# A change to a kernel

A Trainium2 kernel in raw Bass. Each change is traced through the code before it is run; then its result is given, and at the end why.

## The inputs

From the reference program:

~~~python
D_MODEL = 1024
BATCH = 1
SEQ = 256
DEPTH = 4
N_MIXERS = 3
HEAD_DIM = 64
RMS_EPS = 1e-6
SWA_Q_HEADS = D_MODEL // HEAD_DIM
SWA_KV_HEADS = SWA_Q_HEADS // 4
SWA_WINDOW = 128
ROPE_THETA = 150000.0
GLA_HEADS = 4
GLA_DK = D_MODEL // 2
GLA_DV = D_MODEL
GLA_RANK = 16
GLA_TAU = 16.0
GLA_CHUNK = 64
FOX_HEADS = D_MODEL // HEAD_DIM
FOX_BLOCK = 128
D_FF = -(-8 * D_MODEL // (3 * 256)) * 256
DEPTH_2 = 1
MIX_WIDTH = D_MODEL
WIDTH_A = MIX_WIDTH // 2
WIDTH_B = MIX_WIDTH - WIDTH_A
N_HEADS_A = WIDTH_A // HEAD_DIM
DIFF_V_DIM = 2 * HEAD_DIM
N_HEADS_B = WIDTH_B // DIFF_V_DIM
DILATED_PATTERNS = ((128, 1), (512, 4), (2048, 16))
D_FF_2 = 2816
CONV_WIDTH = 3
NUM_BUCKETS = 32
MAX_DISTANCE = 2048
N_BIAS_HEADS = N_HEADS_A + N_HEADS_B
Q_BLOCK = 128
EPS = 1e-6
NEG = -1e30
PROJ_WIDTH = 3 * WIDTH_A + 2 * N_HEADS_B * 2 * HEAD_DIM + WIDTH_B
_drawn_inputs = setup_inputs
def setup_inputs(seed=0):
    out = dict(first_inputs(seed))
    for name, value in second_inputs(seed + 1).items():
        if name != "x":
            out[name + "_2"] = value
    return out
def setup_inputs(seed=0):
    import zlib
    import numpy as np
    out = dict(_drawn_inputs(seed))
    spreads = {}
    factors = {'swa_sinks': 8.0,
     'gla_b_gate': 5.493,
     'gla_head_norm': 4.97,
     'q_norm_a_2': 8.0,
     'k_norm_a_2': 8.0,
     'q_norm_b_2': 6.807,
     'k_norm_b_2': 6.977,
     'lambda_q1_2': 3.159,
     'lambda_k1_2': 2.955,
     'lambda_q2_2': 16.102,
     'lambda_k2_2': 13.156,
     'conv_b_2': 5.098}
    for name, (base, spread) in spreads.items():
        noise = np.random.default_rng([zlib.crc32(name.encode()), seed]).standard_normal(out[name].shape)
        drawn = base * np.exp(spread * noise) if base else spread * noise
        out[name] = __import__('jax').numpy.asarray(drawn.astype(out[name].dtype))
    for name, factor in factors.items():
        out[name] = (out[name] * factor).astype(out[name].dtype)
    return out
~~~

## The kernel

This version passes the check below. Parts that the changes do not touch are left out, as marked.

~~~python
from contextlib import ExitStack
import math
import numpy as np
import concourse.bass as bass
from concourse import mybir
F32 = mybir.dt.float32
F32R = mybir.dt.float32r
BF16 = mybir.dt.bfloat16
ACT = mybir.ActivationFunctionType
ALU = mybir.AluOpType
AXX = mybir.AxisListType.X
P = 128
D = 1024
S = 256
C = D // P
FF = 2816
STEPS = FF // 256
UC = 256
UNIT = 2048
RAW = 6
CV = 3
ADA_UNITS = 12
EPS = 1e-6
NEG = -1.0e30
HD = 64
DK = 128
TAU = 16.0
SUB = 16
# ... lines 29 to 31 left out
IN_UNITS = {"swa": 6, "gla": 12, "fox": 12, "b2": 12}
OUT_UNITS = 4
FFN_UNITS = 3 * STEPS
# ... lines 35 to 42 left out
PAR_AT, PAR_N = columns([("c", 16), ("ada_b", 48 * 5), ("gain", 8 * 11), ("conv", 16 * STEPS), ("qkn", 4),
                         ("subln", 1), ("bgate", 4), ("hnorm", 2), ("lam", 4), ("sinks", 32), ("bf", 1),
                         ("rel", 12), ("gateup", 512)])
class Plan:
    def __init__(self, kinds):
        self.kinds = kinds
        self.n = len(kinds)
        self.uin, self.uout, self.uffn = [], [], []
        u = 0
# ... lines 52 to 66 stand in the diff
        for on_pool in self.pool_unit:
            p += on_pool
            v += not on_pool
            self.vec_count.append(v)
            self.pool_count.append(p)
        self.norm = []
        n = 0
        self.final_norm = None
        for k in kinds:
            if k == "b2":
                self.final_norm = n
                n += 1
# ... lines 79 to 86 stand in the diff
    if kind == "gla":
        return []
    out = []
# ... lines 90 to 94 left out
def program(nc, weights, ada, x_in, cst_in, par_in, w16_in, onehot_in, scratch, out, kinds=KINDS):
    plan = Plan(kinds)
# ... lines 97 to 99 left out
    with ctx:
        def sb(name, shape, dt=F32):
            return ctx.enter_context(nc.sbuf_tensor(name, shape, dt))
        def sem(name):
            return ctx.enter_context(nc.semaphore(name))
        raw = sb("raw", [P, RAW, UNIT])
# ... lines 106 to 108 left out
        acc = sb("acc", [P, 2, 512])
        X = sb("X", [P, C, S])
        XN = sb("XN", [P, C, S])
        hhi = sb("hhi", [P, C, S], F32R)
        hlo = sb("hlo", [P, C, S], F32R)
        QT = sb("QT", [P, 8, S])
        KT = sb("KT", [P, 8, S])
        SCR = sb("SCR", [P, 6, 512])
# ... lines 117 to 119 left out
        PAR = sb("PAR", [P, PAR_N])
        w16hi = sb("w16hi", [P, 2, P], F32R)
        w16lo = sb("w16lo", [P, 2, P], F32R)
        RB = sb("RB", [P, 2, S])
        MOD = sb("MOD", [P, 2, 48])
        AFF = sb("AFF", [P, 2, C])
# ... lines 126 to 136 left out
        zeros = sb("zeros", [16, 512], BF16)
        LC = sb("LC", [16, 3, S])
        V = XN[:].rearrange("p c s -> p (c s)").rearrange("p (t n) -> p t n", t=2)
# ... lines 140 to 145 stand in the diff
            return PAR[:, PAR_AT[name] + a:PAR_AT[name] + a + n]
        ident, ones = cst("ident", P), cst("ones", P)
        def two(ap):
            return ap.rearrange("p (a b) -> p a b", a=2)
        def bc(ap, n):
            return ap.unsqueeze(1).to_broadcast([P, n, ap.shape[1]])
        par_in_s, cst_in_s, x_in_s, w16_in_s, oh_in_s = (sem(n) for n in ("par_loaded", "cst_loaded", "x_loaded", "w16_loaded", "onehot_loaded"))
# ... lines 153 to 158 stand in the diff
        ev_act, ev_vec = sem("projection_read_act"), sem("projection_read_vec")
        aux_in, aux_pe, aux_roots, aux_done = sem("aux_squares"), sem("aux_product"), sem("aux_roots"), sem("aux_done")
        small_pe = sem("narrow_projection")
        lc_done = sem("log_forget_ready")
        lc_act = sem("log_forget_act")
        s_ready, s_masked, st_max, att_exp, att_den = (sem(n) for n in ("scores_ready", "scores_masked", "max_ready", "exp_ready", "den_ready"))
        p_norm, p_comb, pt_ready, pt_read, pv_done = (sem(n) for n in ("probs_normalised", "probs_combined", "probs_transposed", "probs_copied", "pv_ready"))
        o_hi, o_lo = sem("out_hi"), sem("out_lo")
        d_sq, d_sum, d_root, d_o = sem("diff_squares"), sem("diff_sums"), sem("diff_roots"), sem("diff_out32")
        sg_done, a32_done, ahi_done, alo_done = sem("silu_gate"), sem("act_product"), sem("act_hi"), sem("act_lo")
        cv_act, cv_vec = sem("conv_centre"), sem("conv_sides")
        g_act, g_vec, g_pe, g_kt = sem("gla_act"), sem("gla_vec"), sem("gla_pe"), sem("gla_keys_copied")
        vec_link, act_link = sem("vec_link"), sem("act_link")
        pro_act, pro_vec, pro_pe = sem("prologue_act"), sem("prologue_vec"), sem("prologue_pe")
        bias_out = [sem(f"bias_stored{i}") for i in range(2)]
        bias_in = [sem(f"bias_loaded{i}") for i in range(2)]
        bias_add = sem("bias_counted")
        out_s = sem("stored")
# ... lines 177 to 358 left out
        def gla_pe(pe, narrow):
# ... lines 360 to 376 left out
            for h in range(4):
                pe.wait_ge(g_vec, gv[f"kf{h}"])
                for c in range(4):
                    for b in range(4):
                        r = 64 * (c % 2)
                        col = P * h + 64 * (c // 2) + SUB * b
# ... lines 383 to 410 left out
        def _(sp):
            def load_unit(u, add=0, more=0):
                s_ = u % RAW
                loop = not isinstance(add, int)
                src = weights[bass.ds(sp.snap(u + more) if loop else u, 1)].rearrange("a p n -> p (a n)")
                if u >= RAW:
                    if plan.pool_unit[u - RAW]:
                        need = plan.pool_count[u - RAW] + 2 * add
                        sp.wait_ge(lo_pool, sp.snap(need) if loop else need)
                    else:
                        need = plan.vec_count[u - RAW] + 4 * add
                        sp.wait_ge(lo_vec, sp.snap(need) if loop else need)
# ... lines 423 to 431 stand in the diff
                        sp.wait_ge(ada_acc, sp.snap(need) if loop else need)
                    if loop:
# ... lines 434 to 456 stand in the diff
                        if i == 3:
                            load_ada(ADA_UNITS * l + 11)
                f = plan.uffn[l]
                for u in range(9 if l == 0 else plan.uout[l], f):
# ... lines 461 to 466 stand in the diff
                    sp.wait_ge(g_vec, len(GV))
                with sp.Fori(0, 5) as i:
                    for st in range(2):
                        for j in range(3):
                            load_unit(f + 2 + 3 * st + j, add=i, more=6 * i)
# ... lines 472 to 477 left out
            sp.wait_ge(x_ready, 8 * plan.norms)
            sp.dma_start(out, X[:]).then_inc(out_s, 16)
            sp.wait_ge(out_s, 16)
        @block.gpsimd
        def _(pool):
            def lo(u, add=0):
                if not plan.pool_unit[u]:
                    return
                pool.wait_ge(hi_done, u + 1 + 6 * add)
                pool.tensor_tensor(wlo[:, u % CV, :], raw[:, u % RAW, :], whi[:, u % CV, :].bitcast(F32), ALU.subtract).then_inc(lo_pool, 1)
# ... lines 488 to 496 left out
            for l, kind in enumerate(kinds):
                for i in range(IN_UNITS[kind]):
                    lo(plan.uin[l] + i + 2)
                if kind == "b2":
                    def bias_load(g):
# ... lines 502 to 510 left out
                        for qt in range(2):
                            src = bass.AP(tensor=scratch.tensor, offset=h0 * P * 512 + P - 1 + P * (1 - qt),
                                          ap=[[511, P], [P * 512, nh], [1, S]])
                            dst = adar[:, g % 2, :].rearrange("p (h t s) -> p h t s", h=4, t=2)[:, 0:nh, qt, :]
# ... lines 515 to 553 left out
        def _(act):
# ... lines 555 to 559 left out
            def hi(u, add=0):
                act.wait_ge(raw_in[u % RAW], 16 * (u // RAW + 1) + 16 * add)
                if u >= CV:
                    act.wait_ge(pe_unit, u - CV + 1 + 6 * add)
                act.activation(whi[:, u % CV, :], raw[:, u % RAW, :], ACT.Copy).then_inc(hi_done, 1)
            def softmax_set():
                act.preload_act_table_set("natural_log_exp_and_others")
# ... lines 567 to 573 stand in the diff
                    else:
                        act.wait_ge(x_ready, 8 * (n - 1) + 2 * q + 2)
                    act.activation(XN[:, 2 * q:2 * q + 2, :], X[:, 2 * q:2 * q + 2, :], ACT.Square).then_inc(norm_sq, 1)
# ... lines 577 to 586 stand in the diff
            act.activation(w16hi[:].rearrange("p a b -> p (a b)"), SCR[:, 4, 0:2 * P], ACT.Copy).then_inc(pro_act, 1)
            softmax_set()
            if has_b2:
                for h in range(12):
# ... lines 591 to 593 left out
                    act.activation(SCR[:, h % 2, :], bank[h % 2][:], ACT.Copy).then_inc(pro_act, 1)
# ... lines 595 to 599 left out
            hi(0)
            hi(1)
            for l, kind in enumerate(kinds):
# ... lines 603 to 609 stand in the diff
                    a = aux0[l] + aux.index(i)
                    if a >= 2:
                        act.wait_ge(aux_done, a - 1)
                    act.wait_ge(pe_unit, u0 + i + 1)
                    src = bank[IB[i % 4]][:]
                    act.activation(SCR[:, a % 2, :], src, ACT.Copy if kind == "swa" else ACT.Square).then_inc(aux_in if kind == "b2" else ev_act, 1)
# ... lines 616 to 621 left out
                for i in range(IN_UNITS[kind]):
# ... lines 623 to 625 left out
                    else:
                        act.wait_ge(pe_unit, u0 + i + 1)
                        src = bank[IB[i % 4]][:]
                        if kind == "swa":
                            dst, fn, sc = V[:, :, 0:UC], ACT.Copy, 1.0
                        elif kind == "b2":
                            dst, fn, sc = V[:, :, UC * {4: 0, 5: 1, 10: 2, 11: 3}[i]:][:, :, 0:UC], ACT.Copy, 1.0
                        elif kind == "gla":
                            if i < 4:
                                dst, fn, sc = QT[:, 2 * i:2 * i + 2, :], ACT.Copy, float(DK) ** -0.5 if i < 2 else 1.0
                            elif i < 8:
                                dst, fn, sc = V[:, :, UC * (i - 4):UC * (i - 3)], ACT.Copy, 1.0
                            else:
                                dst, fn, sc = KT[:, 2 * (i - 8):2 * (i - 8) + 2, :], ACT.Silu, 1.0
                        else:
                            if i < 8:
                                dst, fn, sc = (QT if i < 4 else KT)[:, 2 * (i % 4):2 * (i % 4) + 2, :], ACT.Copy, 1.0
                            else:
                                dst, fn, sc = V[:, :, UC * (i - 8):UC * (i - 7)], ACT.Copy, 1.0
# ... lines 645 to 659 left out
                for it in range(n + 5):
# ... lines 661 to 672 left out
                    if 0 <= j < n:
# ... lines 674 to 679 left out
                        act.activation(pt[J % 2][:, 0:w], bank[4 + J % 2][:, 0:w], ACT.Copy).then_inc(pt_read, 1)
                    j = it - 3
                    if 0 <= j < n and j % 2 == 1:
                        g, qt, nk, diff = jobs[l][j]
                        if not diff:
                            act.wait_ge(pv_done, j0 + j + 1)
                            act.activation(hhi[:, g, :], bank[6 + g % 2][:, 0:S], ACT.Copy).then_inc(o_hi, 1)
                        else:
# ... lines 688 to 691 left out
                            root(RB[:, 0, :], RB[:, 1, :], bank[6 + g % 2][:, S:2 * S], P, epsd).then_inc(d_root, 1)
                            act.wait_ge(d_o, k + 1)
# ... lines 694 to 700 stand in the diff
                    if kind == "b2":
                        for h in range(2):
                            act.wait_ge(pe_unit, (f if s_ == 0 else f + 2 + 3 * (s_ - 1)) + h + 1 + 6 * add)
                            if not (first and s_ == 0):
                                act.wait_ge(a32_done, STEPS * l + s_ + 2 * add)
                            for t in range(2):
                                w = PAR_AT["conv"] + 16 * s_ + 8 * h + 4 * t
                                dst = SCR[:, h, 256 * t:256 * t + 256]
# ... lines 709 to 712 left out
                        src = SCR[:, 0, :]
                    else:
                        act.wait_ge(pe_unit, (f if s_ == 0 else f + 2 + 3 * (s_ - 1)) + 1 + 6 * add)
                        if not (first and s_ == 0):
                            act.wait_ge(a32_done, STEPS * l + s_ + 2 * add)
                        src = bank[0][:]
                    act.activation(SCR[:, 2, :], src, ACT.Silu).then_inc(sg_done, 1)
                def ffn_hi(s_, add=0):
                    act.wait_ge(a32_done, STEPS * l + s_ + 1 + 2 * add)
# ... lines 722 to 737 left out
        def _(v):
# ... lines 739 to 743 left out
            def lo(u, add=0):
                if plan.pool_unit[u]:
                    return
                v.wait_ge(hi_done, u + 1 + 6 * add)
                v.tensor_tensor(wlo[:, u % CV, :], raw[:, u % RAW, :], whi[:, u % CV, :].bitcast(F32), ALU.subtract).then_inc(lo_vec, 1)
            def ada_sum(a, h, par_, blk, first=False):
                v.wait_ge(ada_in[h], 16 * a + 16)
                dst = acc[:, par_, :]
                for k in range(4):
                    w = adar[:, h, 512 * k:512 * k + 512]
                    cc = CC[:, 8 * blk + 4 * h + k:8 * blk + 4 * h + k + 1]
                    if h == 0 and k == 0:
                        if not first:
                            v.wait_ge(ada_t, a - 1)
                        v.tensor_scalar(dst, w, cc, None, ALU.mult).then_inc(ada_acc, 1)
# ... lines 759 to 808 stand in the diff
            v.wait_ge(cst_in_s, 16)
            link(v.tensor_scalar(nsink[:], par("sinks", 32), -1.0, None, ALU.mult))
            link(v.tensor_scalar(sublns[:], par("subln", 1), 1.0 - LAMBDA_INIT, None, ALU.mult))
            lq = par("lam", 4).rearrange("p (a b) -> p a b", b=2)
            v.tensor_tensor(lam[:, 0:2], lq[:, :, 0], lq[:, :, 1], ALU.mult).then_inc(pro_vec, 1)
# ... lines 814 to 825 stand in the diff
                link(v.tensor_scalar(lam[:, 5:6], lam[:, 4:5], -LAMBDA_INIT, None, ALU.add))
                link(v.tensor_scalar(lam[:, 4:5], lam[:, 5:6], -1.0, 1.0, ALU.mult, ALU.max))
                link(v.tensor_tensor(lam[:, 4:5], lam[:, 4:5], lam[:, 5:6], ALU.max))
                link(v.reciprocal(lam[:, 6:7], lam[:, 4:5]))
                link(v.tensor_tensor(lam[:, 7:8], lam[:, 6:7], lam[:, 5:6], ALU.mult))
                link(v.tensor_scalar(epsd[:], lam[:, 6:7], lam[:, 6:7], EPS, ALU.mult, ALU.mult))
                link(v.tensor_scalar(epsd[:], epsd[:], 1e-36, None, ALU.max))
            for l, kind in enumerate(kinds):
                if kind == "b2":
                    norm(plan.final_norm)
                if l == 0:
                    v.wait_ge(x_in_s, 16)
                affine(l, 0)
                norm(plan.norm[l], l, 0)
                u0 = plan.uin[l]
                aux = aux_units.get(kind, [])
                def aux_read(i):
                    k = aux.index(i)
                    a = aux0[l] + k
                    if kind == "swa":
# ... lines 846 to 853 left out
                        else:
                            for kv in range(4):
                                src = slice(64 * (kv % 2), 64 * (kv % 2) + 64)
# ... lines 857 to 861 left out
                    else:
                        v.wait_ge(aux_roots, a - aux0[l] + 1)
                        dst = QT if i in (0, 1, 6, 7) else KT
                        t0 = {0: 0, 1: 2, 2: 0, 3: 2, 6: 4, 7: 6, 8: 4, 9: 6}[i]
                        gcol = (0 if i in (0, 1) else 1 if i in (2, 3) else 2 if i in (6, 7) else 3)
                        v.scalar_tensor_tensor(out=dst[:, t0:t0 + 2, :].rearrange("p a b -> p (a b)"), in0=bank[IB[i % 4]][:], scalar=par("qkn", 1, gcol),
                                               in1=SCR[:, 3 + a % 2, :], op0=ALU.mult, op1=ALU.mult).then_inc(aux_done, 1)
# ... lines 869 to 883 stand in the diff
                        ada_read(ADA_UNITS * l + 11)
                    if i - 1 in aux:
                        aux_read(i - 1)
                if kind == "fox":
                    v.wait_ge(small_pe, 1)
                    v.tensor_scalar(LC[:, 0, :], bank[2][0:16, 0:S], par("bf", 1)[0:16], None, ALU.add).then_inc(lc_done, 1)
                    v.wait_ge(lc_act, 1)
                    link(v.scalar_tensor_tensor(out=LC[:, 0, :], in0=LC[:, 0, :], scalar=0.0, in1=LC[:, 1, :], op0=ALU.min, op1=ALU.subtract))
                    link(v.tensor_tensor_scan(LC[:, 1, :], ones[0:16, 0:1].to_broadcast([16, S]), LC[:, 0, :], 0.0, ALU.mult, ALU.add))
                    v.tensor_scalar(LC[:, 2, :], LC[:, 1, :], -8.0, None, ALU.mult)
                    v.tensor_scalar(LC[:, 0, :], LC[:, 1, :], 8.0, None, ALU.mult).then_inc(lc_done, 1)
                if kind == "gla":
                    gla_vec(v)
# ... lines 897 to 902 stand in the diff
                        v.wait_ge(s_ready, J + 1)
                        if it >= 3:
# ... lines 905 to 919 left out
                        v.scalar_tensor_tensor(out=t, in0=PS[:, 2 * (J % 2):2 * (J % 2) + 2, 0:nk], scalar=HD ** -0.5, in1=mask,
                                               op0=ALU.mult, op1=ALU.add).then_inc(s_masked, 1)
# ... lines 922 to 932 left out
                    if 0 <= j < n:
# ... lines 934 to 941 left out
                        else:
# ... lines 943 to 946 left out
                            v.scalar_tensor_tensor(out=t[:, 0, :], in0=t[:, 1, :], scalar=rd[:, 1:2], in1=t[:, 0, :], op0=ALU.mult, op1=ALU.add).then_inc(p_comb, 1)
                            v.wait_ge(p_comb, comb_of[l, j])
                    j = it - 3
                    if 0 <= j < n and j % 2 == 1:
                        g, qt, nk, diff = jobs[l][j]
                        o = 8 * l + g
                        if not diff:
                            v.wait_ge(o_hi, o + 1)
                            v.tensor_tensor(hlo[:, g, :], bank[6 + g % 2][:, 0:S], hhi[:, g, :].bitcast(F32), ALU.subtract).then_inc(o_lo, 1)
                        else:
                            k = g - 4
                            v.wait_ge(d_root, k + 1)
                            if k:
                                v.wait_ge(o_lo, o)
                            v.scalar_tensor_tensor(out=SCR[:, 5, S:2 * S], in0=bank[6 + g % 2][:, 0:S], scalar=sublns[:, 0:1], in1=RB[:, 1, :],
                                                   op0=ALU.mult, op1=ALU.mult).then_inc(d_o, 1)
# ... lines 963 to 974 stand in the diff
                                               op0=ALU.mult, op1=ALU.add).then_inc(x_ready, 1)
                affine(l, 1)
                norm(plan.norm[l] + 1, l, 1)
                f = plan.uffn[l]
                more = l + 1 < L
                a0 = ADA_UNITS * (l + 1)
                def ffn_act(s_, add=0):
                    if kind == "b2":
                        for h in range(2):
# ... lines 984 to 987 left out
                            for tap in range(2):
                                for t in range(2):
                                    w = PAR_AT["conv"] + 16 * s_ + 8 * h + 4 * t + (0 if tap == 0 else 2) + 32 * add
                                    src = b[:, t, 0:S - 1] if tap == 0 else b[:, t, 1:S]
                                    dst = d[:, t, 1:S] if tap == 0 else d[:, t, 0:S - 1]
# ... lines 993 to 1001 left out
                    if not (isinstance(add, int) and s_ == 0):
                        v.wait_ge(alo_done, STEPS * l + s_ + 2 * add)
                    v.tensor_tensor(SCR[:, 3, :], val, SCR[:, 2, :], ALU.mult).then_inc(a32_done, 1)
# ... lines 1005 to 1010 left out
                with v.Fori(0, 5) as i:
                    for st in range(2):
# ... lines 1013 to 1016 left out
                        if more:
                            ada_sum(a0 + 1 + st + 2 * i, 1, (a0 + 1 + st) % 2, blk_of(l + 1))
                        ffn_act(1 + st, add=i)
                        lo(f + 6 + 3 * st, add=i)
                        if more:
                            ada_reduce(a0 + st + 2 * i, (l + 1) % 2, 4 * st + 8 * i, 48 * (l + 1) + 4 * st + 8 * i)
# ... lines 1023 to 1030 stand in the diff
        def _(pe):
            def split_product(o, w, h, first, last):
                for n_, (a, b) in enumerate(((0, 0), (0, 1), (1, 0))):
                    m = pe.matmul(o, w(a), h(b), start=first and n_ == 0, stop=last and n_ == 2, skip_group_check=True)
                return m
            def unit_ready(u, add=0):
                wait_split(pe, u, 4 * add, 2 * add)
# ... lines 1038 to 1050 stand in the diff
                                m = pe.matmul(o, hs[x][:, c, P * t:P * t + P], wt(a), start=(c == 0 and n_ == 0), stop=(c == C - 1 and n_ == 2))
# ... lines 1052 to 1057 stand in the diff
                        pe.wait_ge(norm_sq, 4 * n + c // 2 + 1)
                    m = pe.matmul(bank[3][:, 0:S], ones, XN[:, c, :], start=(c == 0), stop=(c == C - 1))
# ... lines 1060 to 1087 stand in the diff
                sum_squares(plan.norm[l])
                u0 = plan.uin[l]
                aux = aux_units.get(kind, [])
# ... lines 1091 to 1102 left out
                token = {"swa": (5,), "gla": (4, 5, 6, 7), "fox": (8, 9, 10, 11), "b2": (4, 5, 10, 11)}[kind]
                before = norm_parts(plan.split_norm(plan.norm[l]))
                for i in range(IN_UNITS[kind]):
                    if i >= 4:
                        s_, n_ = reads[l, i - 4]
                        if s_ is ev_vec:
# ... lines 1109 to 1126 stand in the diff
                ea, ev = reads_end[l]
                pe.wait_ge(ev_act, ea)
# ... lines 1129 to 1135 stand in the diff
                if kind == "gla":
                    gla_pe(pe, narrow)
                n = len(jobs[l])
                j0 = job0[l]
                for it in range(n + 5):
                    if it < n:
# ... lines 1142 to 1156 left out
                    if 0 <= j < n:
# ... lines 1158 to 1166 left out
                        for h in range(1 if diff else 2):
                            for kt in range(nk // P):
                                m = pe.transpose(bank[4 + J % 2][:, nk * h + P * kt:nk * h + P * kt + P], t[:, h, P * kt:P * kt + P], ident)
                        m.then_inc(pt_ready, 1)
                    j = it - 3
                    if 0 <= j < n:
                        J = j0 + j
                        g, qt, nk, diff = jobs[l][j]
# ... lines 1175 to 1180 stand in the diff
                                o, col, w = bank[6 + g % 2][:, P * qt:P * qt + P], 512 + P * (g - 4), P
                            else:
                                o, w = bank[6 + g % 2][64 * h:64 * h + 64, P * qt:P * qt + P], HD
                                col = HD * (g // 2 if kind == "swa" else 2 * g + h)
                            for kt in range(nk // P):
                                m = pe.matmul(o, V[:, kt, col:col + w], pt[:, nk * h + P * kt:nk * h + P * kt + P], start=(kt == 0), stop=(kt == nk // P - 1))
                        m.then_inc(pv_done, 1)
# ... lines 1188 to 1205 stand in the diff
                    if kind == "b2":
                        pe.wait_ge(cv_vec, 8 * (s_ - 1) + 4 * b + 4 + 16 * add)
                    else:
                        pe.wait_ge(sg_done if b == 0 else a32_done, STEPS * l + s_ + 2 * add)
                def down(u, s_, add=0):
                    unit_ready(u, add)
                    pe.wait_ge(alo_done, STEPS * l + s_ + 1 + 2 * add)
                    for c in range(C):
                        o = bank[4 + c // 2][:, S * (c % 2):S * (c % 2) + S]
# ... lines 1215 to 1223 stand in the diff
                    for st in range(2):
                        bank_free(1 + st, 0, i)
                        half(f + 2 + 3 * st, 0, i)
                        bank_free(1 + st, 1, i)
                        half(f + 3 + 3 * st, 1, i)
# ... lines 1229 to 1265 left out
def pack(i, kinds, source):
# ... lines 1267 to 1270 left out
    units, ada, ada_b, gains = [], [], [], []
    for kind, src in zip(kinds, source):
# ... lines 1273 to 1296 left out
    par = np.zeros((P, PAR_N), np.float32)
# ... lines 1298 to 1321 left out
def build(nc, shapes, kinds=KINDS):
    aps = {k: nc.dram_tensor(k, shape, F32, kind="ExternalInput").ap() for k, shape in shapes.items()}
    scratch = nc.dram_tensor("bias_rows", (12, P, 512), F32, kind="Internal").ap()
# ... lines 1325 to 1335 left out
~~~

## The check

Each version is built for the chip and then run in the instruction-level simulator with its race detector on. The run must end, and the outputs must be finite and agree with the reference within bounds. A version can fail by a data race, a semaphore race, a deadlock, NaN or inf, wrong values, a read of memory that it has not written, or a refusal by the build. The simulator fills memory that was never written with NaN and refuses most reads of bytes that still belong to an earlier tile. The race detector takes semaphore waits and drains, with what follows from them, as order. Queue order serves between TensorE's matmuls and transposes, except in the row-tile case below; on another engine it does not order a compute instruction's write after an earlier compute instruction's read, whatever the distance. It also counts as data races, when nothing orders them, two engines on one PSUM bank and 32-partition quadrant, reads included; two matmuls from different row tiles of one tiling mode into one bank and quadrant; and two Pool instructions in which different Q7 cores both read or both write the same 16 partitions, the cores being counted from each operand's start partition. A wait on an engine's compute instruction covers its earlier compute instructions. Most reads of SBUF or PSUM bytes last written under another tensor's name are refused, padding included.

## Change 1, to the kernel above

~~~diff
--- before.py
+++ after.py
@@ -52,15 +52,15 @@
         self.pool_unit = []
         for k in kinds:
             self.uin.append(u)
-            self.pool_unit += [i % 3 == 0 for i in range(IN_UNITS[k])]
+            self.pool_unit += [i % 3 == 1 for i in range(IN_UNITS[k])]
             u += IN_UNITS[k]
             self.uout.append(u)
             self.pool_unit += [False, True, False, False]
             u += OUT_UNITS
             self.uffn.append(u)
-            self.pool_unit += [i % 3 == 0 for i in range(FFN_UNITS)]
+            self.pool_unit += [i % 3 == 1 for i in range(FFN_UNITS)]
             u += FFN_UNITS
-        self.pool_unit.append(True)
+        self.pool_unit.append(False)
         self.units = u + 1
         self.vec_count, self.pool_count = [], []
         v = p = 0
@@ -79,8 +79,6 @@
             self.norm.append(n)
             n += 2
         self.norms = n
-    def h_count(self, n):
-        return 12 * n - (8 if self.final_norm is not None and n > self.final_norm else 0)
     def split_norm(self, n):
         return n - (self.final_norm is not None and n > self.final_norm)
 def attention_jobs(kind):
@@ -140,6 +138,7 @@
         PS = ctx.enter_context(nc.psum_tensor("PS", [P, 8, 512], F32))
         bank = [PS[:, i, :] for i in range(8)]
         IB = [0, 1, 4, 5]
+        ada_sums = PS[:, 2, 0:4]
         def cst(name, n, a=0):
             return CST[:, CST_AT[name] + a:CST_AT[name] + a + n]
         def par(name, n, a=0):
@@ -153,6 +152,7 @@
         raw_in = [sem(f"raw_loaded{i}") for i in range(RAW)]
         ada_in = [sem(f"ada_loaded{i}") for i in range(2)]
         hi_done, lo_vec, lo_pool, pe_unit = sem("hi_split"), sem("lo_split_vec"), sem("lo_split_pool"), sem("unit_multiplied")
+        y_done = sem("down_bank_done")
         ada_acc, ada_t, ada_mod = sem("ada_accumulated"), sem("ada_transposed"), sem("ada_reduced")
         norm_sq, norm_sum, norm_r, norm_h, norm_hi, norm_lo = (sem(n) for n in ("norm_squares", "norm_sums", "norm_roots", "norm_h32", "norm_hi", "norm_lo"))
         x_ready, aff_s = sem("x_updated"), sem("norm_affine")
@@ -423,9 +423,9 @@
                 if loop:
                     sp.nop()
                 sp.dma_start(raw[:, s_, :], src).then_inc(raw_in[s_], 16)
-            def load_ada(a):
+            def load_ada(a, chunks=(0, 1)):
                 loop = not isinstance(a, int)
-                for h in range(2):
+                for h in chunks:
                     src = ada[bass.ds(sp.snap(2 * a + h) if loop else 2 * a + h, 1)].rearrange("a p n -> p (a n)")
                     if loop or a:
                         need = 8 * (a - 1) + 4 * (h + 1)
@@ -434,23 +434,23 @@
                         sp.nop()
                     sp.dma_start(adar[:, h, :], src).then_inc(ada_in[h], 16)
             sp.dma_start(PAR[:], par_in).then_inc(par_in_s, 16)
+            sp.dma_start(SCR[0:32, 5, :], onehot_in).then_inc(oh_in_s, 16)
             load_ada(0)
-            sp.dma_start(X[:], x_in).then_inc(x_in_s, 16)
             sp.dma_start(CST[:], cst_in).then_inc(cst_in_s, 16)
             sp.dma_start(SCR[:, 4, 0:2 * P], w16_in).then_inc(w16_in_s, 16)
-            sp.dma_start(SCR[0:32, 5, :], onehot_in).then_inc(oh_in_s, 16)
             load_ada(1)
+            sp.dma_start(X[:], x_in).then_inc(x_in_s, 16)
             load_ada(2)
+            load_unit(0)
+            load_unit(1)
             load_ada(3)
+            load_unit(2)
             for l, kind in enumerate(kinds):
                 if l == 0:
-                    for i in range(3):
-                        load_unit(i)
                     for i in range(6):
-                        load_ada(4 + i)
+                        if i < 4:
+                            load_ada(4 + i // 2, (i % 2,))
                         load_unit(i + 3)
-                    load_ada(10)
-                    load_ada(11)
                 else:
                     for i in range(IN_UNITS[kind]):
                         load_unit(plan.uin[l] + i)
@@ -461,6 +461,9 @@
                     load_unit(u)
                 load_unit(f)
                 load_unit(f + 1)
+                if l == 0:
+                    for a in range(6, ADA_UNITS):
+                        load_ada(a)
                 more = l + 1 < L
                 a0 = ADA_UNITS * (l + 1)
                 if kind == "gla":
@@ -567,7 +570,7 @@
             def root(dst_log, dst, src, width, eps=epsb):
                 link(act.activation(dst_log, src, ACT.Ln, scale=1.0 / width, bias=eps[:]))
                 return act.activation(dst, dst_log, ACT.Exp, scale=-0.5)
-            def norm(n):
+            def norm(n, l=None, which=0):
                 for q in range(4):
                     if n == 0:
                         act.wait_ge(x_in_s, 16)
@@ -577,10 +580,9 @@
                 act.wait_ge(norm_sum, n + 1)
                 root(RB[:, 0, :], RB[:, 1, :], bank[3][:, 0:S], D).then_inc(norm_r, 1)
                 if n != plan.final_norm:
-                    m = plan.split_norm(n)
-                    for q in range(4):
-                        act.wait_ge(norm_h, plan.h_count(n) + 3 * q + 3)
-                        act.activation(hhi[:, 2 * q:2 * q + 2, :], XN[:, 2 * q:2 * q + 2, :], ACT.Copy).then_inc(norm_hi, 1)
+                    for k in range(C):
+                        act.wait_ge(norm_h, C * plan.split_norm(n) + k + 1)
+                        act.activation(hhi[:, k, :], XN[:, k, :], ACT.Identity, bias=MOD[:, l % 2, 24 * which + k:24 * which + k + 1]).then_inc(norm_hi, 1)
             act.wait_ge(par_in_s, 16)
             act.activation(CC[:], par("c", 16), ACT.Silu).then_inc(pro_act, 1)
             act.wait_ge(w16_in_s, 16)
@@ -603,7 +605,7 @@
                 softmax_set()
                 if kind == "b2":
                     norm(plan.final_norm)
-                norm(plan.norm[l])
+                norm(plan.norm[l], l, 0)
                 u0 = plan.uin[l]
                 aux = aux_units.get(kind, [])
                 def aux_copy(i):
@@ -694,7 +696,7 @@
                             act.activation(hhi[:, g, :], SCR[:, 5, S:2 * S], ACT.Copy).then_inc(o_hi, 1)
                 for i in range(OUT_UNITS):
                     hi(plan.uout[l] + i + 2)
-                norm(plan.norm[l] + 1)
+                norm(plan.norm[l] + 1, l, 1)
                 f = plan.uffn[l]
                 def ffn_gate(s_, add=0):
                     first = isinstance(add, int)
@@ -759,50 +761,42 @@
                     else:
                         v.wait_ge(ada_acc, 8 * a + 4 * h + k)
                         v.scalar_tensor_tensor(out=dst, in0=w, scalar=cc, in1=dst, op0=ALU.mult, op1=ALU.add).then_inc(ada_acc, 1)
-            def ada_reduce(a, lp, col, bias_col):
+            def ada_reduce(a, lp, col, bias_col, src=ada_sums):
                 v.wait_ge(ada_t, a + 1)
-                m = MOD[:, lp, bass.ds(col, 4)]
-                v.tensor_reduce(m, bank[2][:].rearrange("p (a b) -> p a b", b=P), AXX, ALU.add).then_inc(ada_mod, 1)
-                v.wait_ge(ada_mod, 2 * a + 1)
-                v.tensor_tensor(m, m, PAR[:, bass.ds(PAR_AT["ada_b"] + bias_col, 4)], ALU.add).then_inc(ada_mod, 1)
+                v.tensor_tensor(MOD[:, lp, bass.ds(col, 4)], src, PAR[:, bass.ds(PAR_AT["ada_b"] + bias_col, 4)], ALU.add).then_inc(ada_mod, 1)
             def blk_of(l):
                 return 1 if kinds[l] == "b2" else 0
             def ada_all(a):
                 l = a // ADA_UNITS
                 for h in range(2):
                     ada_sum(a, h, a % 2, blk_of(l), first=a < 2)
-            def ada_read(a):
+            def ada_read(a, src=ada_sums):
                 l, j = divmod(a, ADA_UNITS)
-                ada_reduce(a, l % 2, 4 * j, 48 * l + 4 * j)
+                ada_reduce(a, l % 2, 4 * j, 48 * l + 4 * j, src)
             def affine(l, which):
-                v.wait_ge(ada_mod, 2 * (ADA_UNITS * l + (3 if which == 0 else 9)) + 2)
+                v.wait_ge(ada_mod, ADA_UNITS * l + (3 if which == 0 else 9) + 1)
                 sc = MOD[:, l % 2, 8 + 24 * which:16 + 24 * which]
                 v.scalar_tensor_tensor(out=AFF[:, which, :], in0=sc, scalar=1.0, in1=par("gain", 8, 8 * plan.norm[l] + 8 * which),
                                        op0=ALU.add, op1=ALU.mult).then_inc(aff_s, 1)
                 v.wait_ge(aff_s, 2 * l + which + 1)
             def norm(n, l=None, which=0):
                 v.wait_ge(norm_r, n + 1)
-                c = plan.h_count(n)
-                def lows(q):
-                    m = plan.split_norm(n)
-                    v.wait_ge(norm_hi, 4 * m + q + 1)
-                    v.tensor_tensor(hlo[:, 2 * q:2 * q + 2, :], XN[:, 2 * q:2 * q + 2, :], hhi[:, 2 * q:2 * q + 2, :].bitcast(F32), ALU.subtract).then_inc(norm_lo, 1)
-                for q in range(4):
-                    s_ = slice(2 * q, 2 * q + 2)
-                    v.tensor_tensor(XN[:, s_, :], X[:, s_, :], bc(RB[:, 1, :], 2), ALU.mult).then_inc(norm_h, 1)
-                    c += 1
-                    v.wait_ge(norm_h, c)
-                    for k in (2 * q, 2 * q + 1):
-                        if l is None:
-                            v.tensor_scalar(X[:, k, :], XN[:, k, :], par("gain", 1, 8 * n + k), None, ALU.mult).then_inc(x_ready, 1)
-                        else:
-                            v.tensor_scalar(XN[:, k, :], XN[:, k, :], AFF[:, which, k:k + 1], MOD[:, l % 2, 24 * which + k:24 * which + k + 1],
-                                            ALU.mult, ALU.add).then_inc(norm_h, 1)
-                            c += 1
-                    if l is not None and q >= 1:
-                        lows(q - 1)
+                def low(k):
+                    v.wait_ge(norm_hi, C * plan.split_norm(n) + k + 1)
+                    v.scalar_tensor_tensor(out=hlo[:, k, :], in0=XN[:, k, :], scalar=MOD[:, l % 2, 24 * which + k:24 * which + k + 1],
+                                           in1=hhi[:, k, :].bitcast(F32), op0=ALU.add, op1=ALU.subtract).then_inc(norm_lo, 1)
+                for k in range(C):
+                    if l is None:
+                        v.scalar_tensor_tensor(out=X[:, k, :], in0=X[:, k, :], scalar=par("gain", 1, 8 * n + k), in1=RB[:, 1, :],
+                                               op0=ALU.mult, op1=ALU.mult).then_inc(x_ready, 1)
+                    else:
+                        v.scalar_tensor_tensor(out=XN[:, k, :], in0=X[:, k, :], scalar=AFF[:, which, k:k + 1], in1=RB[:, 1, :],
+                                               op0=ALU.mult, op1=ALU.mult).then_inc(norm_h, 1)
+                        if k >= 2:
+                            low(k - 2)
                 if l is not None:
-                    lows(3)
+                    low(C - 2)
+                    low(C - 1)
             link(v.memset(zeros[:], 0.0))
             v.memset(epsb[:], EPS).then_inc(pro_vec, 1)
             v.wait_ge(par_in_s, 16)
@@ -814,12 +808,13 @@
             v.wait_ge(pro_act, 2)
             v.tensor_tensor(w16lo[:].rearrange("p a b -> p (a b)"), SCR[:, 4, 0:2 * P], w16hi[:].rearrange("p a b -> p (a b)").bitcast(F32), ALU.subtract).then_inc(pro_vec, 1)
             for a in range(4):
+                if a == 3:
+                    lo(0)
+                    lo(1)
                 ada_all(a)
                 if a >= 1:
                     ada_read(a - 1)
             ada_read(3)
-            lo(0)
-            lo(1)
             if has_b2:
                 v.wait_ge(pro_act, 15)
                 link(v.tensor_tensor(lam[:, 4:5], lam[:, 3:4], lam[:, 2:3], ALU.subtract))
@@ -869,15 +864,10 @@
                         v.wait_ge(aux_done, a + 1)
                 for i in range(IN_UNITS[kind]):
                     lo(u0 + i + 2)
-                    if l == 0 and i < 6:
-                        ada_all(4 + i)
-                        if i >= 1:
-                            ada_read(4 + i - 1)
-                    if l == 0 and i == 5:
-                        for a in (10, 11):
-                            ada_read(a - 1)
-                            ada_all(a)
-                        ada_read(11)
+                    if l == 0 and i < 4:
+                        ada_sum(4 + i // 2, i % 2, (i // 2) % 2, blk_of(l))
+                    if l == 0 and i in (3, 5):
+                        ada_read(4 + i // 4)
                     if l > 0 and i == 2:
                         ada_all(ADA_UNITS * l + 11)
                     if l > 0 and i == 4:
@@ -897,6 +887,8 @@
                 n = len(jobs[l])
                 j0 = job0[l]
                 for it in range(n + 5):
+                    if l == 0 and it % 2 == 0 and 6 <= it // 2 + 3 < ADA_UNITS:
+                        ada_read(it // 2 + 3, PS[:, 6 + (it // 2 + 1) % 2, 0:4])
                     if it < n:
                         J = j0 + it
                         g, qt, nk, diff = jobs[l][it]
@@ -963,12 +955,14 @@
                             v.wait_ge(d_o, k + 1)
                             v.wait_ge(o_hi, o + 1)
                             v.tensor_tensor(hlo[:, g, :], SCR[:, 5, S:2 * S], hhi[:, g, :].bitcast(F32), ALU.subtract).then_inc(o_lo, 1)
+                    if l == 0 and 6 <= 5 + it // 2 < ADA_UNITS:
+                        ada_sum(5 + it // 2, it % 2, (5 + it // 2) % 2, blk_of(l))
                 xb = 8 * plan.norm[l]
                 for i in range(OUT_UNITS):
                     lo(plan.uout[l] + i + 2)
                     v.wait_ge(pe_unit, plan.uout[l] + i + 1)
                     if i == 0:
-                        v.wait_ge(ada_mod, 2 * (ADA_UNITS * l + 5) + 2)
+                        v.wait_ge(ada_mod, ADA_UNITS * l + 5 + 1)
                     for t in range(2):
                         k = 2 * i + t
                         v.scalar_tensor_tensor(out=X[:, k, :], in0=bank[IB[i]][:, S * t:S * t + S], scalar=MOD[:, l % 2, 16 + k:17 + k], in1=X[:, k, :],
@@ -1023,8 +1017,11 @@
                 if more:
                     lo(plan.uin[l + 1] + 1)
                     ada_read(a0 + 10)
-                v.wait_ge(pe_unit, f + FFN_UNITS)
                 for k in range(8):
+                    if k < 6:
+                        v.wait_ge(y_done, 3 * l + k // 2 + 1)
+                    else:
+                        v.wait_ge(pe_unit, f + FFN_UNITS)
                     v.scalar_tensor_tensor(out=X[:, k, :], in0=bank[4 + k // 2][:, S * (k % 2):S * (k % 2) + S], scalar=MOD[:, l % 2, 40 + k:41 + k],
                                            in1=X[:, k, :], op0=ALU.mult, op1=ALU.add).then_inc(x_ready, 1)
         @block.tensor
@@ -1038,13 +1035,11 @@
             hs = (hhi, hlo)
             ws = (whi, wlo)
             acts = (ahi, alo)
-            def project(u, b, token_major=False, before=None):
+            def project(u, b, token_major=False):
                 unit_ready(u)
                 for t in range(2):
                     o = bank[b][:, S * t:S * t + S]
                     for c in range(C):
-                        if before and t == 0:
-                            before(c)
                         wt = lambda a: ws[a][:, u % CV, UC * c:UC * c + UC]
                         if token_major:
                             for n_, (a, x) in enumerate(((0, 0), (0, 1), (1, 0))):
@@ -1052,6 +1047,19 @@
                         else:
                             m = split_product(o, lambda a: wt(a)[:, P * t:P * t + P], lambda x: hs[x][:, c, :], c == 0, c == C - 1)
                 m.then_inc(pe_unit, 1)
+            def project_pair(u, before):
+                for b in range(2):
+                    pe.matmul(bank[b][:], zeros[:, 0:P], zeros[:], start=True, stop=True)
+                unit_ready(u)
+                unit_ready(u + 1)
+                for c in range(C):
+                    before(c)
+                    for b in range(2):
+                        for t in range(2):
+                            m = split_product(bank[b][:, S * t:S * t + S], lambda a: ws[a][:, (u + b) % CV, UC * c + P * t:UC * c + P * t + P],
+                                              lambda x: hs[x][:, c, :], False, c == C - 1)
+                        if c == C - 1:
+                            m.then_inc(pe_unit, 1)
             def sum_squares(n):
                 for c in range(C):
                     if c % 2 == 0:
@@ -1060,28 +1068,31 @@
                 m.then_inc(norm_sum, 1)
             def norm_parts(m):
                 def before(c):
-                    if c % 2 == 0:
-                        pe.wait_ge(norm_lo, 4 * m + c // 2 + 1)
+                    pe.wait_ge(norm_lo, C * m + c + 1)
                 return before
-            def ada_turn(a, par_, first=False):
+            def ada_turn(a, par_, first=False, dst=ada_sums):
                 pe.wait_ge(ada_acc, 8 * a + 8)
                 if not first:
-                    pe.wait_ge(ada_mod, 2 * a)
+                    pe.wait_ge(ada_mod, a)
                 for k in range(4):
-                    m = pe.transpose(bank[2][:, P * k:P * k + P], acc[:, par_, P * k:P * k + P], ident)
+                    m = pe.matmul(dst[:, k:k + 1], acc[:, par_, P * k:P * k + P], ones[:, 0:1], start=True, stop=True)
                 m.then_inc(ada_t, 1)
             pe.wait_ge(cst_in_s, 16)
             if has_b2:
                 pe.wait_ge(oh_in_s, 16)
                 pe.wait_ge(par_in_s, 16)
                 for h in range(12):
+                    if h and h % 3 == 0:
+                        ada_turn(h // 3 - 1, (h // 3 - 1) % 2, first=h == 3)
                     if h >= 2:
                         pe.wait_ge(pro_act, 2 + h - 1)
                     pe.matmul(bank[h % 2][:], par("rel", 1, h)[0:32].to_broadcast([32, P]), SCR[0:32, 5, :], start=True, stop=True).then_inc(pro_pe, 1)
                 pe.wait_ge(pro_vec, 2)
                 pe.matmul(bank[7][:, 0:2], ones, lam[:, 0:2], start=True, stop=True).then_inc(pro_pe, 1)
-            for a in range(4):
-                ada_turn(a, a % 2, first=a == 0)
+                ada_turn(3, 1)
+            else:
+                for a in range(4):
+                    ada_turn(a, a % 2, first=a == 0)
             for l, kind in enumerate(kinds):
                 if kind == "b2":
                     sum_squares(plan.final_norm)
@@ -1109,18 +1120,18 @@
                             pe.wait_ge(aux_done, aux0[l] + aux.index(i - 4) + 1)
                         else:
                             pe.wait_ge(s_, n_)
-                    project(u0 + i, IB[i % 4], i in token, before if i == 0 else None)
+                    if i == 0:
+                        project_pair(u0, before)
+                    elif i > 1:
+                        project(u0 + i, IB[i % 4], i in token)
                     if i - 1 in aux:
                         aux_product(i - 1)
-                    if l == 0 and i < 6:
-                        ada_turn(4 + i, i % 2)
-                    if l == 0 and i == 5:
-                        ada_turn(10, 0)
-                        ada_turn(11, 1)
+                    if l == 0 and i in (2, 4):
+                        ada_turn(4 + i // 4, i // 4)
                     if l > 0 and i == 3:
                         ada_turn(ADA_UNITS * l + 11, 1)
                 def narrow(w):
-                    pe.wait_ge(ada_mod, 2 * (ADA_UNITS * l + 12))
+                    pe.wait_ge(ada_mod, ADA_UNITS * (l + 1))
                     for c in range(C):
                         m = split_product(bank[2][0:16, 0:S], lambda a: (w16hi, w16lo)[a][:, w, 16 * c:16 * c + 16], lambda x: hs[x][:, c, :], c == 0, c == C - 1)
                     return m
@@ -1129,7 +1140,7 @@
                 if aux:
                     pe.wait_ge(aux_done, aux0[l] + len(aux))
                 if jobs[l]:
-                    pe.wait_ge(ada_mod, 2 * ADA_UNITS * (l + 1))
+                    pe.wait_ge(ada_mod, ADA_UNITS * (l + 1) if l else 6)
                 if kind == "fox":
                     narrow(1).then_inc(small_pe, 1)
                     pe.wait_ge(lc_done, 2)
@@ -1175,6 +1186,8 @@
                         pe.wait_ge(pt_read, J + 1)
                         if g >= 2 and qt == 0:
                             pe.wait_ge(o_lo, 8 * l + g - 1)
+                            if l == 0:
+                                pe.wait_ge(ada_mod, 6 + g - 1)
                         pt = SCR[:, 3 + J % 2, :]
                         for h in range(1 if diff else 2):
                             if diff:
@@ -1188,18 +1201,21 @@
                         if diff and qt == 1:
                             pe.wait_ge(d_sq, g - 4 + 1)
                             pe.matmul(bank[6 + g % 2][:, S:2 * S], ones, SCR[:, 5, 0:S], start=True, stop=True).then_inc(d_sum, 1)
-                for i in range(OUT_UNITS):
-                    project(plan.uout[l] + i, IB[i], False, (lambda c: pe.wait_ge(o_lo, 8 * l + c + 1)) if i == 0 else None)
+                    k = (it - 5) // 2
+                    if l == 0 and it % 2 == 1 and 0 <= k < ADA_UNITS - 6:
+                        pe.wait_ge(o_lo, k + 1)
+                        ada_turn(6 + k, k % 2, dst=PS[:, 6 + k % 2, 0:4])
+                project_pair(plan.uout[l], lambda c: pe.wait_ge(o_lo, 8 * l + c + 1))
+                for i in range(2, OUT_UNITS):
+                    project(plan.uout[l] + i, IB[i])
                 sum_squares(plan.norm[l] + 1)
                 f = plan.uffn[l]
                 before = norm_parts(plan.split_norm(plan.norm[l] + 1))
-                def half(u, b, add=0, before=None):
+                def half(u, b, add):
                     unit_ready(u, add)
                     for t in range(2):
                         o = bank[b][:, S * t:S * t + S]
                         for c in range(C):
-                            if before and t == 0:
-                                before(c)
                             m = split_product(o, lambda a: ws[a][:, u % CV, UC * c + P * t:UC * c + P * t + P], lambda x: hs[x][:, c, :], c == 0, c == C - 1)
                     m.then_inc(pe_unit, 1)
                 def bank_free(s_, b, add):
@@ -1215,9 +1231,10 @@
                         for t in range(2):
                             m = split_product(o, lambda a: ws[a][:, u % CV, D * t + P * c:D * t + P * c + P],
                                               lambda x: acts[x][:, s_ % 2, S * t:S * t + S], False, True)
+                        if s_ == STEPS - 1 and c % 2 and c < C - 1:
+                            m.then_inc(y_done, 1)
                     m.then_inc(pe_unit, 1)
-                half(f, 0, before=before)
-                half(f + 1, 1)
+                project_pair(f, before)
                 for b in range(4, 8):
                     pe.matmul(bank[b][:], zeros[:, 0:P], zeros[:], start=True, stop=True)
                 with pe.Fori(0, 5) as i:
~~~

### Trace

1. The diff, hunk by hunk.
 - Plan: input and FFN units go to Pool on `i % 3 == 1` instead of 0. The output row `[False, True, False, False]` stays. `h_count` goes.
 - `ada_sums = PS[:, 2, 0:4]`; new semaphore `y_done`.
 - SP: `load_ada` takes chunks. X and onehot loads move, units 0 and 1 come earlier, and the layer-0 ada loads 6 to 11 come after unit f+1.
 - ACT: `hhi` becomes Identity with bias MOD, per chunk.
 - DVE: `ada_reduce` is one add; the norm is fused; `lo(0)` moves ahead of `ada_all(3)`; layer-0 ada work moves into attention, in banks 6 and 7; the residual waits on `y_done`.
 - PE: `project_pair` with zero matmuls in banks 0 and 1; `ada_turn` as matmul by ones; new `ada_mod` values.

2. Prologue: does anything wait in a ring? DVE runs ada 0, 1, read 0, 2, read 1, then `lo(0)`, which needs `hi_done` 1. PE takes `ada_turn(0..2)` at h=3, 6, 9, needing `ada_acc` 8, 16, 24 and `ada_mod` 0, 1, 2; all of these precede `lo(0)` on DVE. ACT then gets its bank copies. SP loads unit 0 after `load_ada(2)`, which needs `ada_acc` 16. No ring shows in the printed lines. Onehot goes to SCR row 5 under its own semaphore, and PE waits `oh_in_s`.

3. Is the ones matmul the same sum? `acc[:, par_, 128k:128k+128]` is stationary and `ones[:, 0:1]` moves, so the output is [128, 1], the sum over partitions that transpose and reduce gave. Each matmul has start and stop, so clearing bits in the bank harms no open group. The DVE add has one PSUM input. The count is one per unit, and 2a becomes a in every printed wait.

4. Attention, layer 0 (swa), 16 jobs. For k=0: sums of a=6 at it=2, 3; PE turn at it=5 after `o_lo >= 1`, when bank 6 (g=0) has been read by ACT and DVE; DVE read at it=6 from `PS[:, 6 + (3 + 1) % 2]`, bank 6. The next user, g=2 at it=7, waits `ada_mod >= 6 + 2 - 1` = 7, which read 6 supplies. For k=5: turn at it=15, read at it=16, bank 7; g=7 at it=17 waits 12. The order closes on `pe.wait_ge(ada_mod, 6 + g - 1)`.

5. Norm. `norm_h`, `norm_hi` and `norm_lo` each count 8 per split norm, and the waits use `C * plan.split_norm(n) + k + 1`. The final norm adds only 8 `x_ready`. DVE overwrites the squares after `norm_r`, hence after PE's `norm_sum`. ACT's Identity bias reads MOD, whose DVE writes precede the `norm_h` increment. `hlo` = XN + shift - hhi is the same quantity as before.

6. `project_pair` writes zeros to banks 0 and 1 before `before(0)`. Is the last reader ordered? At a norm, `sum_squares` has already waited `norm_sq`, which after the first norm follows `x_ready`, so ACT and DVE readers are covered. After attention, the last probabilities waited for come after the score reads. For gla the readers stand in omitted lines and are not judged.

7. `y_done`: at s_=10, three increments at c=1, 3, 5, banks 4, 5, 6; DVE waits 3l+1, +2, +3, then `pe_unit` for bank 7. Each bank is finished when it is read.

8. Units in the FFN loop. `load_unit(f + 2 + 3 * st + j, add=i, more=6 * i)` picks its wait statically from `plan.pool_unit[u - RAW]`, that is f-4 to f+1, and adds 2i or 4i. For i >= 1 the true previous owner of the slot is f+2 to f+7 plus 6(i-1). Do the two rows agree?
 Static f-4..f+1: F, T, F, F (the output row), F, T.
 True f+2..f+7 under `% 3 == 1`: F, F, T, F, F, T.
 The old rule gave F, T, F, F, T, F in both. Now the second and third entries disagree.

9. Run i=1. Let p0 = `pool_count[f-3]` and v0 = `vec_count[f-4]`.
 - Unit f+8: `lo_vec >= v0+4`. Vector units f-2, f-1, f, f+2 give v0+1 to v0+4, so f+2 is finished. Right.
 - Unit f+9 reuses the slot of f+3, a DVE unit. Its wait is `lo_pool >= p0+2`; Pool units f+1 and f+4 give p0+1 and p0+2. So it waits for Pool's `lo(f+4)`, never for DVE's `lo(f+3)`, which is v0+5.
 - Unit f+10 reuses Pool's f+4 and waits `lo_vec >= v0+5`; the f+4 wait was already made for f+9, so it is covered.
 The pair that may be exposed is the DMA into `raw` for f+9 and DVE's `raw[:, u % RAW, :]` read in `lo(f+3)`; likewise f+15 against `lo(f+9)`, and so on.

10. Could another chain close it? Pool's `lo(f+4)` needs `hi_done`, and `hi(f+4)` needs `pe_unit` for unit f+1; that `pe_unit` wait does not include `lo(f+3)`. In the loop `lo(f+6+3*st)`, which covers f+9, follows `ffn_act(1+st)`, so the `a32_done` that ACT awaits is earlier than that read. In layers with `more`, omitted ada loads may wait on `ada_acc` and order SP behind DVE. The last layer has no next ada, so that cover is absent there. ACT's place for `hi(f+4)` relative to `ffn_gate` stands in omitted lines; b2's gate wait on unit f+3 could cover it only if it comes first.

11. PE's side uses the loop's own units f+2 to f+7, where the new rule repeats with two Pool units per six, so `wait_split` with 4·add and 2·add still fits. Values would probably be right in most timings, but the detector needs order.

12. Weighing: bank reuse in attention closes on its `ada_mod` wait, and the norm counts agree. The fault is the unchanged output row, which makes the looped load of f+9 wait on the wrong engine's counter. The forecast is a data race on `raw` between the weight DMA and DVE's low split, most exposed in the last layer; the doubt lies in the omitted ACT and SP lines that might order it by accident.

Verdict before the run: it fails with a data race (chance of passing: 17 in 100).

### Result

The version failed with a data race.

~~~text
RaceCondition: Single-core race (core 0)
WRITE(raw) without proper synchronization with prior op READ(raw) which is DVE instruction #332, but this WRITE is only synchronized with DVE instructions through #331. The current op is SDMA packets on HWDGE queue of SP (qSPDynamicHW) engines 0,1,2,3,4,5,6,7,8,9,10,11,12,13,14,15 (#62 on engine 0).
Prior Instruction I-3862 : DVE TensorTensor wait:S[hi_split]>=R[DVE_tmp_3859] out=[dt.float32r@wlo_set+2048:[[6144, 128], [1, 2048]]] in=[dt.float32@raw_set+2048:[[12288, 128], [1, 2048]], dt.float32@whi_set+2048:[[6144, 128], [1, 2048]]] op=AluOpType.subtract  update:S[lo_split_vec]++1
Current Instruction I-153 :  SP DMACopy out=[dt.float32@raw_set+2048:[[12288, 128], [1, 2048]], R64[SP_bcreg0_lo:SP_bcreg0_hi]] in=[dt.float32@weights_set:R[SP_tmp_151][[2048, 128], [1, 2048]], R64[SP_bcreg0_lo:SP_bcreg0_hi]] queue=qSPDynamicHW mode=Copy oob_is_err=True cce_op=AluOpType.bypass single_packet=False ant_dge_precooked=True  update:S[raw_loaded1]+=16
~~~

## Trying a fix

Step 9 found it: register-held wait on `hi_split` and `raw_loaded1` fit layer 0 (f = 10), `lo(f+9)` against f+15, units 19 and 25, not only the last layer. The output row must mirror the FFN pattern, so Pool takes its third unit; FFN assignment stays.

~~~diff
--- before.py
+++ after.py
@@ -56,5 +56,5 @@
             u += IN_UNITS[k]
             self.uout.append(u)
-            self.pool_unit += [False, True, False, False]
+            self.pool_unit += [False, False, True, False]
             u += OUT_UNITS
             self.uffn.append(u)
~~~

Units f-4 to f+1 become F, F, T, F, F, T, equal to f+2 to f+7, so each looped load waits on its slot's true splitter, with four DVE and two Pool units per turn. DVE now splits the second output unit before attention; its `hi_done` needs only earlier input units, so no ring shows. The larger risk is a fault in later layers that the early stop hid, such as the zero matmuls before gla's output projection. A pass is likelier than not. Chance of passing: 71 in 100.

The patched version passed the check.

With the output row changed the check reports no race and the outputs agree; the patched version was not run on a chip. The patch cures the fault: each looped load now waits for the engine that split its slot. The second output unit moves to DVE and the third to Pool; the input and FFN split stays. Another place is the looped wait in `load_unit`. The forecast's "so no ring shows" leaned on left-out ACT lines; the run bears it out.

## Why change 1 failed

The deciding rule comes from the code: a load into `raw` must be ordered after the last read of its slot. The wait on the splitting engine's counter gives that order, unless another wait already covers the read, as in step 9 for f+10. Before the change the i = 0 pattern and the looped one were both F,T,F,F,T,F, so the counter was right.

A chip could be harmed: the Trainium skill says engines synchronise only through semaphores, so weights may be overwritten during the read.

The trace in hindsight. Steps 8 and 9 decided it; their counts (p0+2, v0+4, v0+5) recount correctly, and step 9's "likewise f+15 against `lo(f+9)`" is likely the reported pair. Not borne out: step 12, "most exposed in the last layer". The reported race is in layer 0, and the run stopped there, so the last layer's exposure is not shown. Slot 1 needs f+3 = 1 mod 6. With 6 or 12 input units, 4 output and 33 FFN units, f is 4+l mod 6, so among the five layers for which `ada_b` has columns (48 * 5) only layer 0 fits. The result thus shows for that layer that neither the next-layer ada waits nor ACT's order covered the reported read. Step 3's "2a becomes a in every printed wait" is also too wide: at layer 0 PE's `ada_mod` wait before the attention jobs goes from 24 to 6, not to 12. Steps 6 and 10 rested partly on left-out lines; the patched version's pass shows no race in step 6's zero matmuls.

To carry over. When work is redistributed between engines under a rotating buffer, compare the owner pattern used by a loop's i = 0 waits, including preceding units outside the loop, with the pattern of the units the loop actually overwrites.
